# A change to a kernel

A Trainium2 kernel in raw Bass. Each change is traced through the code before it is run; then its result is given, and at the end why.

## The inputs

From the reference program:

~~~python
D_MODEL = 1024
BATCH = 1
SEQ = 512
DEPTH = 2
N_A = DEPTH // 2
N_B = DEPTH - N_A
HEAD_DIM = 64
MEM_LEN = 256
N_MEM_HEADS = 4
MEM_WIDTH = N_MEM_HEADS * HEAD_DIM
MIX_WIDTH = D_MODEL - MEM_WIDTH
CONV_CH = MIX_WIDTH
CONV_WIDTH = 31
N_FOX_HEADS = MIX_WIDTH // HEAD_DIM
D_FF = 2816
FFN_CONV_WIDTH = 3
BLOCK_Q = 128
RMS_EPS = 1e-6
LN_EPS = 1e-5
GRID_W = 64
CHUNK = 128
Q_BLOCK = 128
D_A = D_MODEL // 2
H_A = 8
HD_A = D_A // H_A
D_B = D_MODEL // 2
H_B = D_B // HEAD_DIM
KV_HEADS = 2
Q_PER_KV = H_B // KV_HEADS
D_KV = KV_HEADS * HEAD_DIM
ROPE_AXIS_DIM = HEAD_DIM // 2
ROPE_THETA = 10000.0
EPS = 1e-6
SPLITS = (D_A, D_A, D_A, D_B, D_KV, D_KV, D_B)
D_IN = sum(SPLITS)
D_MIX = D_A + D_B
_drawn_inputs = setup_inputs
def setup_inputs(seed=0):
    out = dict(first_inputs(seed))
    for name, value in second_inputs(seed + 1).items():
        if name != "x":
            out[name + "_2"] = value
    return out
def setup_inputs(seed=0):
    import zlib
    import numpy as np
    out = dict(_drawn_inputs(seed))
    spreads = {}
    factors = {'ln_b': 2.724, 'g_mem': 6.029, 'ln_a_b_2': 3.948, 'q_norm_g_2': 8.0, 'k_norm_g_2': 8.0}
    for name, (base, spread) in spreads.items():
        noise = np.random.default_rng([zlib.crc32(name.encode()), seed]).standard_normal(out[name].shape)
        drawn = base * np.exp(spread * noise) if base else spread * noise
        out[name] = __import__('jax').numpy.asarray(drawn.astype(out[name].dtype))
    for name, factor in factors.items():
        out[name] = (out[name] * factor).astype(out[name].dtype)
    return out
~~~

## The kernel

This version passes the check below. Parts that the changes do not touch are left out, as marked.

~~~python
from contextlib import ExitStack
import concourse.bass as bass
from concourse import mybir
P = 128
T = 512
TM = 256
D = 1024
KT = D // P
HD = 64
# ... lines 10 to 15 stand in the diff
UNIT = KT * P
SLOTS = 4
AHEAD = SLOTS - 1
N_FOX = 12
N_MEM = 4
# ... lines 21 to 30 left out
U_GLU = 0
U_QM0 = U_GLU + 2 * MT
U_MEM = U_QM0 + 2
U_OUT0 = U_MEM + 8
# ... lines 35 to 47 left out
    for first in (U_DN0, U_DN1):
# ... lines 49 to 66 left out
        self.sem, self.engine, self.n, self.at = sem, engine, 0, 0
    def did(self, ins):
        self.n += 1
        ins.then_inc(self.sem, 1)
        return ins
    def wait(self):
        self.engine.wait_ge(self.sem, self.at + self.n)
    def link(self, ins):
        self.did(ins)
        self.wait()
def two_blocks(nc, wstream, xT, memT, params, consts, rope, wsT, sbT, out):
# ... lines 78 to 81 left out
    MUL, ADD, SUB = ALU.mult, ALU.add, ALU.subtract
    ctx = ExitStack()
    with ctx:
        start = (nc.sbuf_base + 31) // 32 * 32
        cursor = [start]
        def put(name, shape, dt, at=None):
            size = 4 if dt != bf16 else 2
            for n in shape[1:]:
                size *= n
            size = (size + 31) // 32 * 32
            where = cursor[0] if at is None else at
            if at is None:
                cursor[0] += size
            return nc.alloc_sbuf_tensor_at(name, shape, dt, offset=where)
        x = put("x", [P, KT, T], f32)
        xs_hi = put("xs_hi", [P, KT, T], f32r)
        xs_lo = put("xs_lo", [P, KT, T], f32r)
# ... lines 99 to 107 left out
        prob = [put(f"prob{i}", [P, T], f32, fs_at + i * T * 4) for i in range(3)]
        sq = [t_g, t_v]
        chan_sum = put("chan_sum", [P, T], f32, fs_at)
        rstd_ln = put("rstd_ln", [P, T], f32, fs_at + (T + 8) * 4)
        rstd = put("rstd", [P, T], f32)
# ... lines 113 to 119 stand in the diff
        cst = put("cst", [P, 4 * P + 2], f32)
        par = put("par", [P, N_PARAMS], f32)
        ident_b = put("ident_b", [P, P], bf16)
        mask_b = put("mask_b", [P, P], bf16)
        h0 = cursor[0]
        def region():
            at = [h0]
            def take(name, shape, dt=f32):
                n = 4
                for m in shape[1:]:
                    n *= m
                t = put(name, shape, dt, at[0])
                at[0] += (n + 31) // 32 * 32
                assert at[0] <= h0 + 2 * FT * T * 4
                return t
            return take
        assert h0 + 2 * FT * T * 4 <= nc.sbuf_usable_end, (h0 + 2 * FT * T * 4, nc.sbuf_usable_end)
        ident, ones, rotm = cst[:, 0:P], cst[:, P:2 * P], cst[:, 2 * P:3 * P]
        mask = cst[:, 3 * P:4 * P]
        headsel = cst[:, 4 * P:4 * P + 2]
        def col(name, k=0):
            return par[:, PARAMS[name] + k:PARAMS[name] + k + 1]
        take = region()
        hid_hi = take("hid_hi", [P, FT, T], f32r)
        hid_lo = take("hid_lo", [P, FT, T], f32r)
        take = region()
        memx = take("memx", [P, KT, TM])
        mem_hi = take("mem_hi", [P, KT, TM], f32r)
        mem_lo = take("mem_lo", [P, KT, TM], f32r)
        glu = take("glu", [P, MT, T + CW - 1])
        conv = take("conv", [P, MT, T])
        qm0 = take("qm0", [P, 2, T])
        mem_kv0 = take("mem_kv0", [P, 4, TM])
        vm0 = take("vm0", [P, 2, TM])
        pt0 = [take(f"pt0_{i}", [P, 2, T]) for i in range(2)]
# ... lines 155 to 161 stand in the diff
        vst = [take(f"vst{i}", [P, T]) for i in range(2)]
        vf = take("vf", [P, QT, MIX])
        qm1 = take("qm1", [P, 2, T])
        vm1 = take("vm1", [P, 2, TM])
        pt1 = [take(f"pt1_{i}", [P, QT, T]) for i in range(2)]
        fl = [take(f"fl{i}", [P, T]) for i in range(4)]
        take = region()
        qk = take("qk", [P, 5, T])
# ... lines 170 to 184 left out
        bank = [ctx.enter_context(nc.psum_tensor(f"bank{i}", [P, T], f32)) for i in range(8)]
        acc = bank[0:2]
        b_stat, b_cast = bank[2], bank[3]
        b_s = [bank[0], bank[1], bank[4], bank[5]]
        b_t = bank[6:8]
        b_o = bank[2:4]
        b_vt = [bank[6], bank[7]]
        def sem(name):
            return ctx.enter_context(nc.semaphore(name))
        consts_in = sem("consts_in")
        params_in = sem("params_in")
        x_in = [sem("x_in0"), sem("x_in1")]
        mem_in = sem("mem_in")
# ... lines 198 to 201 left out
        unit_used = sem("unit_used")
        acc_free = sem("acc_free")
        consts_b = sem("consts_b")
        split_hi = sem("split_hi")
        split_lo = sem("split_lo")
        squared = sem("squared")
        sq_added = sem("sq_added")
        stat_up = sem("stat_up")
        stat_inv = sem("stat_inv")
        stat_root = sem("stat_root")
        cast_up = sem("cast_up")
        cast_down = sem("cast_down")
        x_new = sem("x_new")
        sum_up = sem("sum_up")
        dve_did = sem("dve_did")
# ... lines 217 to 223 stand in the diff
        s_cent = sem("s_cent")
        vt_up = sem("vt_up")
        vt_down = sem("vt_down")
        at_s = sem("at_s")
        at_max = sem("at_max")
# ... lines 229 to 232 left out
        at_pt = sem("at_pt")
# ... lines 234 to 260 left out
        def attention(name, heads, causal, q_of, k_of, v_of, pt, keys, gates, tile0, read):
# ... lines 262 to 265 left out
            a.i0 = sum(b.n for b in attentions)
# ... lines 267 to 270 left out
        def half(h):
            return slice(HD * (h % 2), HD * (h % 2) + HD)
        def mem_attention(name, qm, kv, vm, pt, read):
            return attention(
                name, N_MEM, False,
                lambda h, qt: qm[half(h), h // 2, qt * P:(qt + 1) * P],
# ... lines 277 to 283 stand in the diff
            lambda h, nk: kf[half(h), h // 2, 0:nk],
            lambda h, kt: vf[:, kt, h * HD:(h + 1) * HD], pt1, T, fl[3], 0,
            lambda p: (split_lo, KT * SP_YF + p + 1))
        att_m1 = mem_attention("m1", qm1, mem_kv1, vm1, pt1, lambda p: (split_lo, KT * SP_YF + MT + p + 1))
        att_g = [attention(
            f"gqa{l}", N_GQA, False,
            lambda h, qt: qk[half(h), h // 2, qt * P:(qt + 1) * P],
            lambda h, nk: qk[half(h), 4, 0:nk],
            lambda h, kt: vtok[:, kt, HD * (h % 2):HD * (h % 2) + HD], pt2, T, None, AT,
# ... lines 293 to 295 left out
        NORMS = [("x", KT, D, RMS_EPS), ("mem", KT, D, RMS_EPS), ("ln", MT, MIX, LN_EPS), ("f0", KT, D, RMS_EPS),
# ... lines 297 to 299 left out
        norm_at = {}
# ... lines 301 to 304 left out
        STATS = ["x", "mem", "ln", "f0", "b", "f1", "fin", "pre0", "qk0", "ln0", "post0", "pre1", "qk1", "ln1", "post1"]
        stat_no = {name: i for i, name in enumerate(STATS)}
        cast_no = {}
# ... lines 308 to 370 left out
        def _(act):
# ... lines 372 to 379 left out
            def high_for(step):
                u = step + AHEAD
                if u < UNITS:
                    high(u)
            def split(no, gain, source, ready=None):
                for k in range(KT):
                    if ready is not None:
                        ready(k)
                    kw = {} if gain is None else {"scale": col(gain, k)}
                    A(xs_hi[:, k, :], source(k), ACT.Copy, **kw).then_inc(split_hi, 1)
            def square(name, k, source):
                base = norm_at[name][1]
                if base + k >= 2:
                    act.wait_ge(sq_added, base + k - 1)
                A(sq[(base + k) % 2][:], source, ACT.Square).then_inc(squared, 1)
            def root(name):
# ... lines 396 to 403 stand in the diff
                    high_for(first + m)
                    act.wait_ge(acc_free, accs_before(first + m) + 1)
                    square(name, m, x[:, m, :])
            def attend(a, hook):
                pairs = a.heads // 2
                for i in range(a.n + 6):
                    if i < a.n:
                        nk = keys_of(a, i % QT)
                        b = a.i0 + i
                        act.wait_ge(at_max, b + 1)
                        if b >= 3:
                            act.wait_ge(at_t, b - 2)
                        A(prob[b % 3][:, 0:nk], b_s[b % 4][:, 0:nk], ACT.Exp, bias=nmax[:, b % 4:b % 4 + 1],
                          accum_out=rsum[:, b % 4:b % 4 + 1]).then_inc(at_exp, 1)
                    if i >= 13 and (i - 13) % 8 == 0 and (i - 13) // 8 < pairs:
                        hook((i - 13) // 8)
            def out_high(a):
                def hook(p):
                    act.wait_ge(at_o, 2 * (a.p0 + p) + 2)
                    A(xs_hi[:, a.tile0 + p, :], b_o[(a.p0 + p) % 2][:], ACT.Copy).then_inc(split_hi, 1)
                return hook
# ... lines 425 to 427 left out
            def ffn(l, up, dn, name):
# ... lines 429 to 431 left out
                with act.Fori(0, FT // 2) as g:
                    for j in range(2):
# ... lines 434 to 438 left out
                        for e, (src, dst) in enumerate(((u_g, t_g), (u_v, t_v))):
# ... lines 440 to 443 left out
                            A(dst[:], src[:, 2:T + 2], ACT.Identity, scale=par[:, bass.ds(ch * 3 + (w0 + 2), 1)],
                              bias=par[:, bass.ds(ch + b0, 1)]).then_inc(tap0, 1)
                        act.wait_ge(taps, n * 2 + 1)
                        A(t_g[:], t_g[:], ACT.Silu).then_inc(silu_g, 1)
                        act.wait_ge(h_mul, n + 1)
                        A(hid_hi[:, pair, :], t_g[:], ACT.Copy).then_inc(h_hi, 1)
                for m in range(KT):
                    for c in range(DOWN_PER_TILE):
                        high_for(dn + m * DOWN_PER_TILE + c)
                    act.wait_ge(acc_free, accs_before(dn) + m + 1)
                    square(name, m, x[:, m, :])
            act.wait_ge(params_in, 16)
# ... lines 456 to 497 stand in the diff
            ffn(0, U_UP0, U_DN0, "b")
            split(SP_KV, "g_kv", lambda k: x[:, k, :])
            root("b")
            for j in range(2 * MT + 1):
                high_for(U_KVF + j)
                if MT <= j - 1 < 2 * MT:
                    t = j - 1 - MT
                    values_down(VT_F + t, vf[:, :, t * P:(t + 1) * P],
                                b_vt[t % 2][:].rearrange("p (q c) -> p q c", c=P))
            act.wait_ge(unit_used, U_Q)
            split(SP_Q, "g_mix1", lambda k: x[:, k, :])
            F = slice(0, N_FOX)
            act.wait_ge(acc_free, accs_before(U_Q))
            A(fl[1][F, :], fl[0][F, :], ACT.Abs, bias=par[F, PARAMS["b_f"]:PARAMS["b_f"] + 1]).then_inc(f_act, 1)
# ... lines 512 to 527 left out
            for l in range(2):
                u0 = U_IN2 + l * L2_UNITS
                a0 = accs_before(u0)
                for k in range(KT):
# ... lines 532 to 537 left out
                    A(xs_hi[:, k, :], x[:, k, :], ACT.Copy, scale=col(f"pre_g{l}", k)).then_inc(split_hi, 1)
                    square(f"pre{l}", k, x[:, k, :])
                root(f"pre{l}")
                for j in range(IN2_UNITS):
                    high_for(u0 + j)
                    act.wait_ge(acc_free, a0 + j + 1)
                    if j < 5:
# ... lines 545 to 551 stand in the diff
                    if j == 11:
# ... lines 553 to 559 stand in the diff
                            act.wait_ge(s_norm, MT + AT * l + t + 1)
                            A(va[:, t, :], va[:, t, :], ACT.Identity, scale=col(f"lna_g{l}", t),
                              bias=col(f"lna_b{l}", t)).then_inc(s_act, 1)
                    if j in (17, 18):
                        for c in (2 * (j - 17), 2 * (j - 17) + 1):
                            act.wait_ge(tok_up, QT * l + c + 1)
                            A(va_tok[:, c, :], b_vt[c % 2][:], ACT.Copy).then_inc(tok_down, 1)
                    if 14 <= j < 18:
                        A(ga[j % 2][:], ga[j % 2][:], ACT.Silu).then_inc(ga_silu, 1)
                    if 18 <= j:
                        A(gb[:, j - 18, :], gb[:, j - 18, :], ACT.Silu).then_inc(gb_silu, 1)
# ... lines 571 to 585 left out
        def _(dve):
# ... lines 587 to 591 left out
            def scaled(dst, u, width=T, by=None, factor=None):
                src = take_acc(u, accs_before(u))
                by = rstd if by is None else by
                p = dst.shape[0]
                if factor is None:
                    V.tensor_tensor(dst, src[0:p, 0:width], by[0:p, 0:width], MUL).then_inc(acc_free, 1)
                else:
                    V.scalar_tensor_tensor(out=dst, in0=src[0:p, 0:width], scalar=factor, in1=by[0:p, 0:width],
                                           op0=MUL, op1=MUL).then_inc(acc_free, 1)
# ... lines 601 to 606 left out
            def add_square(name, k, first_waits=True):
                base = norm_at[name][1]
                dve.wait_ge(squared, base + k + 1)
                src = sq[(base + k) % 2][:]
                if k == 0:
                    V.tensor_copy(sq_sum[:], src).then_inc(sq_added, 1)
                else:
                    dve.wait_ge(sq_added, base + k)
                    V.tensor_tensor(sq_sum[:], sq_sum[:], src, ADD).then_inc(sq_added, 1)
            def invert(name):
                n = stat_no[name]
                if name[:2] == "qk":
                    w, channels, eps = 40, HD, EPS_2
                else:
                    w = QT
                    _, _, channels, eps = NORMS[norm_at[name][0]]
# ... lines 623 to 632 stand in the diff
                dve.wait_ge(cast_down, cast_no[name] + 1)
            def residual(first, name):
                for m in range(KT):
                    u = first + m
                    src = take_acc(u, accs_before(u))
                    V.tensor_tensor(x[:, m, :], x[:, m, :], src[:], ADD).then_inc(acc_free, 1)
                    add_square(name, m)
            def attend(a, hook):
                pairs = a.heads // 2
                for i in range(a.n + 6):
                    if i < a.n:
                        nk = keys_of(a, i % QT)
                        b = a.i0 + i
                        dve.wait_ge(at_s, b + 1)
                        if b >= 4:
                            dve.wait_ge(at_exp, b - 3)
                        V.tensor_reduce(nmax[:, b % 4:b % 4 + 1], b_s[b % 4][:, 0:nk], AX.X, ALU.max,
                                        negate=True).then_inc(at_max, 1)
                    if 1 <= i <= a.n:
                        b = a.i0 + i - 1
                        dve.wait_ge(at_exp, b + 1)
                        if b >= 4:
                            dve.wait_ge(at_p, b - 3)
                        V.reciprocal(rinv[:, b % 4:b % 4 + 1], rsum[:, b % 4:b % 4 + 1]).then_inc(at_inv, 1)
                    if 2 <= i <= a.n + 1:
                        j = i - 2
                        h, qt = j // QT, j % QT
                        nt = keys_of(a, qt) // P
                        b = a.i0 + j
                        dve.wait_ge(at_t, b + 1)
                        if qt == 0 and h >= 2:
                            dve.wait_ge(at_o, 2 * a.p0 + h - 1)
                        V.tensor_copy(a.pt[h % 2][:, 0:nt, qt * P:(qt + 1) * P],
                                      b_t[b % 2][:, 0:nt * P].rearrange("p (k q) -> p k q", q=P)).then_inc(at_pt, 1)
                    if i >= 13 and (i - 13) % 8 == 0 and (i - 13) // 8 < pairs:
                        hook((i - 13) // 8)
# ... lines 669 to 676 stand in the diff
            def ffn(l, up, dn, name):
                acc0 = accs_before(up)
                pairs0 = l * FT
                w0 = PARAMS[f"w_dw_f{l}"]
                own.link(V.memset(u_g[:, 0:2], 0.0))
                V.memset(u_v[:, 0:2], 0.0).then_inc(h_lo, 1)
                dve.wait_ge(h_lo, pairs0 + l + 1)
                with dve.Fori(0, FT // 2) as g:
                    for j in range(2):
                        pair = g * 2 + j
                        n = g * 2 + (pairs0 + j)
                        for e, dst in enumerate((u_g, u_v)):
                            dve.wait_ge(unit_used, g * 4 + (up + 2 * j + e + 1))
                            V.tensor_tensor(dst[:, 2:T + 2], acc[(acc0 + e) % 2][:], rstd[:], MUL).then_inc(acc_free, 1)
                        for e, (src, dst) in enumerate(((u_g, t_g), (u_v, t_v))):
                            ch = pair + e * FT
                            dve.wait_ge(tap0, n * 2 + (e + 1))
                            V.scalar_tensor_tensor(out=dst[:], in0=src[:, 1:1 + T],
                                                   scalar=par[:, bass.ds(ch * 3 + (w0 + 1), 1)], in1=dst[:],
                                                   op0=MUL, op1=ADD).then_inc(tap_mid, 1)
                            dve.wait_ge(tap_mid, n * 2 + (e + 1))
                            V.scalar_tensor_tensor(out=dst[:], in0=src[:, 0:T],
                                                   scalar=par[:, bass.ds(ch * 3 + w0, 1)], in1=dst[:],
                                                   op0=MUL, op1=ADD).then_inc(taps, 1)
                        dve.wait_ge(taps, n * 2 + 2)
                        dve.wait_ge(silu_g, n + 1)
                        V.tensor_tensor(t_g[:], t_g[:], t_v[:], MUL).then_inc(h_mul, 1)
                        dve.wait_ge(h_hi, n + 1)
                        V.tensor_tensor(hid_lo[:, pair, :], t_g[:], hid_hi[:, pair, :].bitcast(f32),
                                        SUB).then_inc(h_lo, 1)
                for m in range(KT):
                    dve.wait_ge(unit_used, dn + (m + 1) * DOWN_PER_TILE)
# ... lines 709 to 760 stand in the diff
                    V.scalar_tensor_tensor(out=src[:, t, :], in0=b_vt[1][:], scalar=-1.0 / (n * P), in1=src[:, t, :],
                                           op0=MUL, op1=ADD).then_inc(s_cent, 1)
            def partial_sum(src, n, last):
                own.link(V.tensor_tensor(chan_sum[:], src[:, 0, :], src[:, 1, :], ADD))
                for t in range(2, n):
                    if t < n - 1:
# ... lines 767 to 773 stand in the diff
            invert("ln")
            spread("ln", rstd_ln)
# ... lines 776 to 783 stand in the diff
            spread("f0", rstd)
            ffn(0, U_UP0, U_DN0, "b")
            split(SP_KV, "g_kv", lambda k: x[:, k, :])
            invert("b")
            spread("b", rstd)
            for t in range(MT):
                scaled(kf[:, t, :], U_KVF + t)
            for t in range(MT):
# ... lines 792 to 796 left out
            dve.wait_ge(acc_free, accs_before(U_Q))
# ... lines 798 to 910 left out
        def _(pe):
# ... lines 912 to 916 left out
            def unit(u, a, hi=xs_hi, lo=xs_lo, width=T, first=None, hook=None, g=0, first_sem=None):
                slot = u % SLOTS
                pe.wait_ge(unit_lo, g * SLOTS + (u + 1))
                if a >= 2:
                    pe.wait_ge(acc_free, g * SLOTS + (a - 1))
                for k in range(KT):
                    if first is not None:
                        pe.wait_ge(split_lo if first_sem is None else first_sem, first + k + 1)
                    last = products(acc[a % 2][:, 0:width], slot, k, hi[:, k, :], lo[:, k, :], k == 0, k == KT - 1)
                    if k == 3 and hook is not None:
                        hook()
                last.then_inc(unit_used, 1)
            def stat(name, src=sq_sum, tiles=QT):
                _, base = norm_at[name]
                count = NORMS[norm_at[name][0]][1]
                pe.wait_ge(sq_added, base + count)
                n = stat_no[name]
                if n:
                    pe.wait_ge(stat_inv, n)
                for q in range(tiles):
                    last = MM(b_stat[:, q:q + 1], src[:, q * P:(q + 1) * P], ones[:, 0:1], start=True, stop=True)
# ... lines 938 to 948 stand in the diff
                if no >= 2:
                    pe.wait_ge(vt_down, no - 1)
                b = b_vt[0 if no >= VT_C0 else no % 2 if no < VT_F else (no - VT_F) % 2]
                for q in range(parts):
                    last = nc.tensor.transpose(b[:, q * P:(q + 1) * P], src[:, q * P:(q + 1) * P], ident)
                last.then_inc(vt_up, 1)
            def attend(a):
                def scores(i):
                    b = a.i0 + i
# ... lines 958 to 961 left out
                    dst = b_s[b % 4][:, 0:nk]
                    last = MM(dst, a.q_of(h, qt), a.k_of(h, nk), start=True, stop=not a.causal)
                    if a.causal:
                        MM(dst, ident[0:N_FOX, h:h + 1].to_broadcast([N_FOX, P]), a.gates[0:N_FOX, 0:nk],
                           start=False, stop=False)
                        last = MM(b_s[b % 4][:, nk - P:nk], ident_b[:], mask_b[:], start=False, stop=True)
# ... lines 968 to 1000 left out
            def ffn(l, up, dn, name, no):
                a0 = accs_before(up)
                for j in range(4):
                    hook = None
                    if j == 0:
                        hook = lambda: stat(name)
                    if j == 1:
                        hook = lambda: cast(name)
# ... lines 1009 to 1014 left out
                with pe.Fori(0, 2) as g:
                    for m in range(4):
                        pe.wait_ge(acc_free, g * 4 + (a0 + m - 1))
                        for c in range(DOWN_PER_TILE):
                            u = dn + m * DOWN_PER_TILE + c
                            pe.wait_ge(unit_lo, g * (4 * DOWN_PER_TILE) + (u + 1))
                            for k in range(KT):
                                t = c * KT + k
                                if t < FT:
                                    last = products(acc[(a0 + m) % 2][:], u % SLOTS, k, hid_hi[:, t, :],
# ... lines 1025 to 1047 stand in the diff
                unit(U_OUT0 + m, accs_before(U_OUT0 + m))
            ffn(0, U_UP0, U_DN0, "f0", SP_F0)
            for j in range(2 * MT + 1):
                unit(U_KVF + j, accs_before(U_KVF + j), first=KT * SP_KV if j == 0 else None,
                     hook=(lambda: stat("b")) if j == 0 else (lambda: cast("b")) if j == 1 else None)
                if j > MT:
                    t = j - 1 - MT
                    pe.wait_ge(acc_free, accs_before(U_KVF + MT + t) + 1)
# ... lines 1056 to 1058 left out
            pe.wait_ge(acc_free, accs_before(U_OUT1))
# ... lines 1060 to 1074 left out
            for l in range(2):
                u0 = U_IN2 + l * L2_UNITS
                a0 = accs_before(u0)
                for j in range(IN2_UNITS):
                    unit(u0 + j, a0 + j, first=KT * (SP_C0, SP_C1)[l] if j == 0 else None,
                         hook=(lambda: stat(f"pre{l}")) if j == 0 else (lambda: cast(f"pre{l}")) if j == 1 else None)
                    if 6 <= j < 11:
# ... lines 1082 to 1085 left out
                        MM(b_s[2 + t % 2][:], rotm, qk[:, t, :], start=True, stop=True).then_inc(rot_up, 1)
                    if j == 7:
                        n = stat_no[f"qk{l}"]
                        pe.wait_ge(q_sq, 5 * (l + 1))
                        pe.wait_ge(stat_inv, n)
                        for t in range(5):
                            for q in range(QT):
                                c = 2 * (t * QT + q)
                                last = MM(b_stat[:, c:c + 2], sq_qk[:, t, q * P:(q + 1) * P], headsel,
                                          start=True, stop=True)
                        last.then_inc(stat_up, 1)
                    if j == 8:
                        pe.wait_ge(acc_free, a0 + 6)
# ... lines 1099 to 1111 stand in the diff
                        MM(b_vt[1][:], ones, chan_sum[:], start=True, stop=True).then_inc(sum_up, 1)
                    if j == 12:
                        stat(f"ln{l}")
                    if j == 14:
                        cast(f"ln{l}")
                    if j in (16, 17):
                        pe.wait_ge(s_act, AT * (l + 1))
                        pe.wait_ge(vt_down, VT_C0 + l + 1)
                        for c in (2 * (j - 16), 2 * (j - 16) + 1):
# ... lines 1121 to 1123 left out
                            for t in range(AT):
                                last = nc.tensor.transpose(b_vt[c % 2][:, t * P:(t + 1) * P],
# ... lines 1126 to 1186 left out
    def put(name, v):
        v = np.asarray(v)
        if v.ndim == 1:
            v = v[:, None]
        n = v.shape[0] // P
        v = v.reshape(n, P, -1).transpose(1, 0, 2).reshape(P, -1)
        cols[:, PARAMS[name]:PARAMS[name] + v.shape[1]] = v
# ... lines 1194 to 1259 left out
~~~

## The check

Each version is built for the chip and then run in the instruction-level simulator with its race detector on. The run must end, and the outputs must be finite and agree with the reference within bounds. A version can fail by a data race, a semaphore race, a deadlock, NaN or inf, wrong values, a read of memory that it has not written, or a refusal by the build. The simulator fills memory that was never written with NaN and refuses most reads of bytes that still belong to an earlier tile.

## Change 1, to the kernel above

~~~diff
--- before.py
+++ after.py
@@ -10,6 +10,8 @@
 MIX = 768
 MT = MIX // P
 CW = 31
+PE_TAPS = 8
+DVE_TAPS = CW - PE_TAPS
 DFF = 2816
 FT = DFF // P
 QT = T // P
@@ -113,7 +115,9 @@
         sq_sum = put("sq_sum", [P, T], f32)
         mem_kv1 = put("mem_kv1", [P, 4, TM], f32)
         small = put("small", [P, 64], f32)
+        small_m = put("small_m", [P, 64], f32)
         small_r = put("small_r", [P, 64], f32)
+        small_t = put("small_t", [P, 64], f32)
         nmax = put("nmax", [P, 4], f32)
         rsum = put("rsum", [P, 4], f32)
         rinv = put("rinv", [P, 4], f32)
@@ -155,7 +159,10 @@
         sqm = [take(f"sqm{i}", [P, TM]) for i in range(2)]
         sqm_sum = take("sqm_sum", [P, TM])
         rstd_m = take("rstd_m", [P, TM])
-        gate = take("gate", [P, T])
+        gate = [take(f"gate{i}", [P, T]) for i in range(2)]
+        x_norm = [take(f"x_norm{i}", [P, T]) for i in range(2)]
+        diag = take("diag", [P, PE_TAPS, P])
+        conv_b = take("conv_b", [P, T])
         take = region()
         qf = take("qf", [P, MT, T])
         kf = take("kf", [P, MT, T])
@@ -217,7 +224,13 @@
         act_did = sem("act_did")
         memsplit_hi = sem("memsplit_hi")
         memsplit_lo = sem("memsplit_lo")
-        a_gate = sem("a_gate")
+        x_normed = sem("x_normed")
+        mem_normed = sem("mem_normed")
+        glu_ok = sem("glu_ok")
+        diag_ok = sem("diag_ok")
+        conv_up = sem("conv_up")
+        conv_down = sem("conv_down")
+        root_ok = sem("root_ok")
         s_sum = sem("s_sum")
         s_norm = sem("s_norm")
         s_act = sem("s_act")
@@ -277,7 +290,7 @@
                 lambda h, nk: kv[half(h), h // 2, 0:nk],
                 lambda h, kt: vm[:, kt, h * HD:(h + 1) * HD], pt, TM, None, MT, read)
         (SP_A, SP_YA, SP_F0, SP_KV, SP_Q, SP_YF, SP_F1, SP_C0, SP_YC0, SP_C1, SP_YC1) = range(11)
-        att_m0 = mem_attention("m0", qm0, mem_kv0, vm0, pt0, lambda p: (split_lo, KT * SP_YA + p + 1))
+        att_m0 = mem_attention("m0", qm0, mem_kv0, vm0, pt0, lambda p: (split_lo, KT * SP_YA + MT + p + 1))
         att_f = attention(
             "fox", N_FOX, True,
             lambda h, qt: qf[half(h), h // 2, qt * P:(qt + 1) * P],
@@ -396,8 +409,6 @@
                 n = stat_no[name]
                 w = 40 if name[:2] == "qk" else 2 if name == "mem" else QT
                 act.wait_ge(stat_inv, n + 1)
-                if n:
-                    act.wait_ge(cast_up, cast_no[name])
                 A(small_r[:, 0:w], small[:, 0:w], ACT.Sqrt).then_inc(stat_root, 1)
             def residual(first, name):
                 for m in range(KT):
@@ -456,42 +467,69 @@
             for k in range(KT):
                 if k % 4 == 0:
                     act.wait_ge(x_in[k // 4], 16)
-                A(xs_hi[:, k, :], x[:, k, :], ACT.Copy, scale=col("g_mix0", k)).then_inc(split_hi, 1)
                 square("x", k, x[:, k, :])
                 if k in (1, 3, 5):
                     high(k // 2)
+            root("x")
+            for k in range(KT):
+                act.wait_ge(x_normed, k + 1)
+                A(xs_hi[:, k, :], x_norm[k % 2][:], ACT.Copy).then_inc(split_hi, 1)
             act.wait_ge(consts_in, 16)
             A(ident_b[:], ident, ACT.Copy).then_inc(consts_b, 1)
             A(mask_b[:], mask, ACT.Copy).then_inc(consts_b, 1)
-            root("x")
-            act.wait_ge(mem_in, 16)
+            def conv_share(t):
+                act.wait_ge(conv_up, t + 1)
+                A(conv[:, t, :], b_s[2 + t % 2][:], ACT.Identity, bias=col("b_dw_a", t)).then_inc(conv_down, 1)
             for t in range(MT):
-                for e in range(2):
-                    high_for(2 * t + e)
-                act.wait_ge(acc_free, 2 * t + 2)
-                A(gate[:], gate[:], ACT.Sigmoid, bias=col("b_glu", MT + t)).then_inc(a_gate, 1)
-            for u in range(U_QM0, U_MEM):
-                high_for(u)
-            for k in range(KT):
-                A(mem_hi[:, k, :], memx[:, k, :], ACT.Copy, scale=col("g_mem", k)).then_inc(memsplit_hi, 1)
-                base = norm_at["mem"][1]
-                act.wait_ge(sq_added, base + k - 1)
-                A(sqm[k % 2][:], memx[:, k, :], ACT.Square).then_inc(squared, 1)
-            root("mem")
-            for u in range(U_MEM, U_OUT0):
-                high_for(u)
+                high_for(2 * t)
+                act.wait_ge(unit_used, 2 * t + 1)
+                A(glu[:, t, CW - 1:], acc[0][:], ACT.Identity, bias=col("b_glu", t)).then_inc(acc_free, 1)
+                if t:
+                    conv_share(t - 1)
+                for tap in range(PE_TAPS):
+                    ins = A(diag[:, tap, :], ident, ACT.Copy, scale=col("w_dw_a", t * CW + DVE_TAPS + tap))
+                ins.then_inc(diag_ok, 1)
+                high_for(2 * t + 1)
+                act.wait_ge(unit_used, 2 * t + 2)
+                if t >= 2:
+                    act.wait_ge(glu_ok, t - 1)
+                A(gate[t % 2][:], acc[1][:], ACT.Sigmoid, bias=col("b_glu", MT + t)).then_inc(acc_free, 1)
+                if t == 3:
+                    act.wait_ge(mem_in, 16)
+                    for k in range(KT):
+                        act.wait_ge(sq_added, norm_at["mem"][1] + k - 1)
+                        A(sqm[k % 2][:], memx[:, k, :], ACT.Square).then_inc(squared, 1)
+                if t == 4:
+                    root("mem")
+                if t == 5:
+                    for k in range(KT):
+                        act.wait_ge(mem_normed, k + 1)
+                        A(mem_hi[:, k, :], memx[:, k, :], ACT.Copy).then_inc(memsplit_hi, 1)
+            for j in range(2):
+                high_for(U_QM0 + j)
+                act.wait_ge(unit_used, U_QM0 + j + 1)
+                A(qm0[:, j, :], acc[j % 2][:], ACT.Copy, scale=HD ** -0.5).then_inc(acc_free, 1)
+                if j == 0:
+                    conv_share(MT - 1)
+            for j in range(8):
+                high_for(U_MEM + j)
+                act.wait_ge(unit_used, U_MEM + j + 1)
+                dst = mem_kv0 if j < 4 else mem_kv1
+                A(dst[:, j % 4, :], acc[j % 2][:, 0:TM], ACT.Copy).then_inc(acc_free, 1)
+                if j == 4:
+                    for t in range(MT):
+                        act.wait_ge(s_cent, t + 1)
+                        square("ln", t, conv[:, t, :])
+                if j == 6:
+                    root("ln")
             for t in range(2):
                 values_down(VT_M0 + t, vm0[:, :, t * P:(t + 1) * P],
                             b_vt[t][:, 0:TM].rearrange("p (k c) -> p k c", c=P))
-            attend(att_m0, out_high(att_m0))
-            for t in range(MT):
-                act.wait_ge(s_cent, t + 1)
-                square("ln", t, conv[:, t, :])
-            root("ln")
             for t in range(MT):
                 act.wait_ge(s_norm, t + 1)
                 own.link(A(conv[:, t, :], conv[:, t, :], ACT.Silu, scale=col("ln_g", t), bias=col("ln_b", t)))
                 A(xs_hi[:, t, :], conv[:, t, :], ACT.Copy).then_inc(split_hi, 1)
+            attend(att_m0, out_high(att_m0))
             residual(U_OUT0, "f0")
             split(SP_F0, "g_ffn0", lambda k: x[:, k, :])
             root("f0")
@@ -545,7 +583,7 @@
                         A(sq_qk[:, j, :], qk[:, j, :], ACT.Square).then_inc(q_sq, 1)
                         A(qk[:, j, :], qk[:, j, :], ACT.Copy,
                           scale=col(f"qn{l}" if j < 4 else f"kn{l}")).then_inc(q_gain, 1)
-                    if j == 8:
+                    if j == 7:
                         root(f"qk{l}")
                     if j == 9:
                         values_down(VT_C0 + l, vtok[:].rearrange("p q c -> p (q c)"), b_vt[0][:])
@@ -553,7 +591,7 @@
                         for t in range(AT):
                             act.wait_ge(s_cent, MT + AT * l + t + 1)
                             square(f"ln{l}", t, va[:, t, :])
-                    if j == 13:
+                    if j == 12:
                         root(f"ln{l}")
                     if j == 15:
                         for t in range(AT):
@@ -623,10 +661,15 @@
                 if name == "mem":
                     w = 2
                 dve.wait_ge(stat_up, n + 1)
-                if n >= 1:
-                    dve.wait_ge(stat_root, n)
-                own.link(V.tensor_scalar(small[:, 0:w], b_stat[:, 0:w], 1.0 / channels, eps, MUL, ADD))
-                V.reciprocal(small[:, 0:w], small[:, 0:w]).then_inc(stat_inv, 1)
+                if n:
+                    dve.wait_ge(cast_up, cast_no[name])
+                own.link(V.tensor_scalar(small_m[:, 0:w], b_stat[:, 0:w], 1.0 / channels, eps, MUL, ADD))
+                V.reciprocal(small[:, 0:w], small_m[:, 0:w]).then_inc(stat_inv, 1)
+                dve.wait_ge(stat_root, n + 1)
+                own.link(V.tensor_tensor(small_t[:, 0:w], small_r[:, 0:w], small_r[:, 0:w], MUL))
+                own.link(V.tensor_tensor(small_t[:, 0:w], small_t[:, 0:w], small_m[:, 0:w], MUL))
+                own.link(V.tensor_scalar(small_t[:, 0:w], small_t[:, 0:w], -0.5, 1.5, MUL, ADD))
+                V.tensor_tensor(small[:, 0:w], small_r[:, 0:w], small_t[:, 0:w], MUL).then_inc(root_ok, 1)
             def spread(name, dst, width=T):
                 dve.wait_ge(cast_up, cast_no[name] + 1)
                 V.tensor_copy(dst[:, 0:width], b_cast[:, 0:width]).then_inc(cast_down, 1)
@@ -669,8 +712,7 @@
             def out_low(a, no):
                 def hook(p):
                     k = a.tile0 + p
-                    first = p if a.tile0 == 0 or no == SP_YA else a.tile0 + p
-                    dve.wait_ge(split_hi, KT * no + first + 1)
+                    dve.wait_ge(split_hi, KT * no + k + 1)
                     V.tensor_tensor(xs_lo[:, k, :], b_o[(a.p0 + p) % 2][:], xs_hi[:, k, :].bitcast(f32),
                                     SUB).then_inc(split_lo, 1)
                 return hook
@@ -709,52 +751,6 @@
                     V.tensor_tensor(x[:, m, :], x[:, m, :], acc[(accs_before(dn) + m) % 2][:],
                                     ADD).then_inc(acc_free, 1)
                     add_square(name, m)
-            dve.wait_ge(params_in, 16)
-            dve.wait_ge(x_in[0], 16)
-            dve.wait_ge(x_in[1], 16)
-            for t in range(MT):
-                V.memset(glu[:, t, 0:CW - 1], 0.0).then_inc(dve_did, 1)
-                own.n += 1
-            for k in range(KT):
-                dve.wait_ge(split_hi, KT * SP_A + k + 1)
-                V.scalar_tensor_tensor(out=xs_lo[:, k, :], in0=x[:, k, :], scalar=col("g_mix0", k),
-                                       in1=xs_hi[:, k, :].bitcast(f32), op0=MUL, op1=SUB).then_inc(split_lo, 1)
-                add_square("x", k)
-            invert("x")
-            spread("x", rstd)
-            own.wait()
-            for t in range(MT):
-                u = U_GLU + 2 * t
-                scaled(glu[:, t, CW - 1:], u)
-                scaled(gate[:], u + 1)
-                dve.wait_ge(a_gate, t + 1)
-                own.link(V.scalar_tensor_tensor(out=glu[:, t, CW - 1:], in0=glu[:, t, CW - 1:],
-                                                scalar=col("b_glu", t), in1=gate[:], op0=ADD, op1=MUL))
-                own.link(V.tensor_scalar(conv[:, t, :], glu[:, t, 0:T], col("w_dw_a", t * CW), col("b_dw_a", t),
-                                         MUL, ADD))
-                for tap in range(1, CW):
-                    own.link(V.scalar_tensor_tensor(out=conv[:, t, :], in0=glu[:, t, tap:tap + T],
-                                                    scalar=col("w_dw_a", t * CW + tap), in1=conv[:, t, :],
-                                                    op0=MUL, op1=ADD))
-            for j in range(2):
-                scaled(qm0[:, j, :], U_QM0 + j, factor=HD ** -0.5)
-            for k in range(KT):
-                dve.wait_ge(memsplit_hi, k + 1)
-                V.scalar_tensor_tensor(out=mem_lo[:, k, :], in0=memx[:, k, :], scalar=col("g_mem", k),
-                                       in1=mem_hi[:, k, :].bitcast(f32), op0=MUL, op1=SUB).then_inc(memsplit_lo, 1)
-                base = norm_at["mem"][1]
-                dve.wait_ge(squared, base + k + 1)
-                if k == 0:
-                    V.tensor_copy(sqm_sum[:], sqm[k % 2][:]).then_inc(sq_added, 1)
-                else:
-                    dve.wait_ge(sq_added, base + k)
-                    V.tensor_tensor(sqm_sum[:], sqm_sum[:], sqm[k % 2][:], ADD).then_inc(sq_added, 1)
-            invert("mem")
-            spread("mem", rstd_m, TM)
-            for j in range(8):
-                dst = mem_kv0 if j < 4 else mem_kv1
-                scaled(dst[:, j % 4, :], U_MEM + j, TM, rstd_m)
-            attend(att_m0, out_low(att_m0, SP_YA))
             def layer_norm(name, base, src, n):
                 dve.wait_ge(sum_up, base[0] + 1)
                 for t in range(n):
@@ -767,7 +763,72 @@
                         own.link(V.tensor_tensor(chan_sum[:], chan_sum[:], src[:, t, :], ADD))
                     else:
                         V.tensor_tensor(chan_sum[:], chan_sum[:], src[:, t, :], ADD).then_inc(s_sum, 1)
-            partial_sum(conv, MT, None)
+            dve.wait_ge(params_in, 16)
+            dve.wait_ge(x_in[0], 16)
+            dve.wait_ge(x_in[1], 16)
+            for t in range(MT):
+                own.did(V.memset(glu[:, t, 0:CW - 1], 0.0))
+            for k in range(KT):
+                add_square("x", k)
+            invert("x")
+            spread("x", rstd)
+            for k in range(KT + 1):
+                if k < KT:
+                    if k >= 2:
+                        dve.wait_ge(split_lo, k - 1)
+                    V.scalar_tensor_tensor(out=x_norm[k % 2][:], in0=x[:, k, :], scalar=col("g_mix0", k), in1=rstd[:],
+                                           op0=MUL, op1=MUL).then_inc(x_normed, 1)
+                if k:
+                    dve.wait_ge(split_hi, k)
+                    V.tensor_tensor(xs_lo[:, k - 1, :], x_norm[(k - 1) % 2][:], xs_hi[:, k - 1, :].bitcast(f32),
+                                    SUB).then_inc(split_lo, 1)
+            def conv_tile(t):
+                dve.wait_ge(acc_free, 2 * t + 2)
+                V.tensor_tensor(glu[:, t, CW - 1:], glu[:, t, CW - 1:], gate[t % 2][:], MUL).then_inc(glu_ok, 1)
+                dve.wait_ge(glu_ok, t + 1)
+                own.link(V.tensor_scalar(conv_b[:], glu[:, t, 0:T], col("w_dw_a", t * CW), None, MUL))
+                for tap in range(1, DVE_TAPS):
+                    if tap == 3:
+                        dve.wait_ge(conv_down, t + 1)
+                    dst = conv[:, t, :] if tap % 2 and tap > 2 else conv_b[:]
+                    if tap > 3:
+                        dve.wait_ge(dve_did, own.n - 1)
+                    elif tap != 3:
+                        own.wait()
+                    own.did(V.scalar_tensor_tensor(out=dst, in0=glu[:, t, tap:tap + T],
+                                                   scalar=col("w_dw_a", t * CW + tap), in1=dst, op0=MUL, op1=ADD))
+                own.wait()
+                own.link(V.tensor_tensor(conv[:, t, :], conv[:, t, :], conv_b[:], ADD))
+                if t == 0:
+                    own.link(V.tensor_copy(chan_sum[:], conv[:, 0, :]))
+                elif t < MT - 1:
+                    own.link(V.tensor_tensor(chan_sum[:], chan_sum[:], conv[:, t, :], ADD))
+                else:
+                    V.tensor_tensor(chan_sum[:], chan_sum[:], conv[:, t, :], ADD).then_inc(s_sum, 1)
+            def mem_low(k):
+                dve.wait_ge(memsplit_hi, k + 1)
+                V.tensor_tensor(mem_lo[:, k, :], memx[:, k, :], mem_hi[:, k, :].bitcast(f32),
+                                SUB).then_inc(memsplit_lo, 1)
+            for t in range(MT):
+                conv_tile(t)
+                if t == 2:
+                    for k in range(KT):
+                        base = norm_at["mem"][1]
+                        dve.wait_ge(squared, base + k + 1)
+                        if k == 0:
+                            V.tensor_copy(sqm_sum[:], sqm[k % 2][:]).then_inc(sq_added, 1)
+                        else:
+                            dve.wait_ge(sq_added, base + k)
+                            V.tensor_tensor(sqm_sum[:], sqm_sum[:], sqm[k % 2][:], ADD).then_inc(sq_added, 1)
+                if t == 3:
+                    invert("mem")
+                if t == 4:
+                    spread("mem", rstd_m, TM)
+                    for k in range(KT):
+                        V.scalar_tensor_tensor(out=memx[:, k, :], in0=memx[:, k, :], scalar=col("g_mem", k),
+                                               in1=rstd_m[:], op0=MUL, op1=MUL).then_inc(mem_normed, 1)
+                    for k in range(KT):
+                        mem_low(k)
             layer_norm("ln", (0,), conv, MT)
             for t in range(MT):
                 add_square("ln", t)
@@ -776,8 +837,9 @@
             for t in range(MT):
                 V.tensor_tensor(conv[:, t, :], conv[:, t, :], rstd_ln[:], MUL).then_inc(s_norm, 1)
             for t in range(MT):
-                dve.wait_ge(split_hi, KT * SP_YA + 2 + t + 1)
+                dve.wait_ge(split_hi, KT * SP_YA + t + 1)
                 V.tensor_tensor(xs_lo[:, t, :], conv[:, t, :], xs_hi[:, t, :].bitcast(f32), SUB).then_inc(split_lo, 1)
+            attend(att_m0, out_low(att_m0, SP_YA))
             residual(U_OUT0, "f0")
             split(SP_F0, "g_ffn0", lambda k: x[:, k, :])
             invert("f0")
@@ -938,11 +1000,11 @@
                 last.then_inc(stat_up, 1)
             def cast(name, tiles=QT):
                 c = cast_no[name]
-                pe.wait_ge(stat_root, stat_no[name] + 1)
+                pe.wait_ge(root_ok, stat_no[name] + 1)
                 if c:
                     pe.wait_ge(cast_down, c)
                 for q in range(tiles):
-                    last = MM(b_cast[:, q * P:(q + 1) * P], small_r[:, q:q + 1].to_broadcast([P, P]), ident,
+                    last = MM(b_cast[:, q * P:(q + 1) * P], small[:, q:q + 1].to_broadcast([P, P]), ident,
                               start=True, stop=True)
                 last.then_inc(cast_up, 1)
             def values_up(no, src, parts):
@@ -1025,23 +1087,40 @@
                                                     hid_lo[:, t, :], t == 0, t == FT - 1)
                             last.then_inc(unit_used, 1)
             pe.wait_ge(consts_in, 16)
+            stat("x")
+            cast("x")
             for j in range(2 * MT + 2):
-                unit(j, j, first=KT * SP_A if j == 0 else None,
-                     hook=(lambda: stat("x")) if j == 0 else (lambda: cast("x")) if j == 1 else None)
-            stat("mem", sqm_sum, 2)
+                unit(j, j, first=KT * SP_A if j == 0 else None)
+                if j >= 2 and j % 2 == 0:
+                    t = j // 2 - 1
+                    pe.wait_ge(glu_ok, t + 1)
+                    pe.wait_ge(diag_ok, t + 1)
+                    if t >= 2:
+                        pe.wait_ge(conv_down, t - 1)
+                    for tap in range(PE_TAPS):
+                        last = MM(b_s[2 + t % 2][:], diag[:, tap, :],
+                                  glu[:, t, DVE_TAPS + tap:DVE_TAPS + tap + T], start=tap == 0, stop=tap == PE_TAPS - 1)
+                    last.then_inc(conv_up, 1)
+                if j == 9:
+                    stat("mem", sqm_sum, 2)
+                if j == 11:
+                    cast("mem", 2)
             for j in range(8):
                 unit(U_MEM + j, accs_before(U_MEM + j), mem_hi, mem_lo, TM, first=0 if j == 0 else None,
-                     hook=(lambda: cast("mem", 2)) if j == 0 else None, first_sem=memsplit_lo)
+                     first_sem=memsplit_lo)
+                if j == 3:
+                    pe.wait_ge(s_sum, 1)
+                    MM(b_vt[1][:], ones, chan_sum[:], start=True, stop=True).then_inc(sum_up, 1)
+                if j == 5:
+                    stat("ln")
             pe.wait_ge(acc_free, accs_before(U_OUT0))
+            cast("ln")
+            pe.wait_ge(s_cent, MT)
             for t in range(2):
                 values_up(VT_M0 + t, mem_kv0[:, 2 + t, :], 2)
             pe.wait_ge(vt_down, VT_M0 + 2)
+            pe.wait_ge(cast_down, cast_no["ln"] + 1)
             attend(att_m0)
-            pe.wait_ge(s_sum, 1)
-            pe.wait_ge(at_pt, att_m0.i0 + att_m0.n)
-            MM(b_vt[1][:], ones, chan_sum[:], start=True, stop=True).then_inc(sum_up, 1)
-            stat("ln")
-            cast("ln")
             pe.wait_ge(at_exp, att_m0.i0 + att_m0.n)
             pe.wait_ge(split_lo, KT * (SP_YA + 1))
             for m in range(KT):
@@ -1099,13 +1178,13 @@
                         values_up(VT_C0 + l, vch, QT)
                     if 9 <= j < 14:
                         t = j - 9
-                        pe.wait_ge(stat_root, stat_no[f"qk{l}"] + 1)
+                        pe.wait_ge(root_ok, stat_no[f"qk{l}"] + 1)
                         pe.wait_ge(cast_down, cast_no[f"qk{l}"] + t)
                         for q in range(QT):
                             for h in range(2):
                                 c = 2 * (t * QT + q) + h
                                 last = MM(b_cast[HD * h:HD * (h + 1), q * P:(q + 1) * P],
-                                          small_r[:, c:c + 1].to_broadcast([P, HD]), ident, start=True, stop=True)
+                                          small[:, c:c + 1].to_broadcast([P, HD]), ident, start=True, stop=True)
                         last.then_inc(cast_up, 1)
                     if j == 10:
                         pe.wait_ge(s_sum, 2 + l)
~~~

### Trace

1. The diff, hunk by hunk:
   - Constants `PE_TAPS = 8`, so `DVE_TAPS = 23`.
   - `small_m` and `small_t`, 256 bytes per partition each.
   - First region: two `gate`, two `x_norm`, `diag`, `conv_b`.
   - Semaphores: `a_gate` goes; `x_normed`, `mem_normed`, `glu_ok`, `diag_ok`, `conv_up`, `conv_down`, `root_ok` come.
   - `att_m0` read count moves by MT.
   - `root` drops its `cast_up` wait.
   - The ACT opening is rewritten: x split, GLU, diagonal weights, memory, LN before attention. Roots in the later loop move from 8 to 7 and 13 to 12.
   - `invert` gains a Newton step and a wait on `stat_root`.
   - `out_low` uses k.
   - DVE opening rewritten.
   - PE `cast` reads `small` after `root_ok`. The PE opening does eight taps in banks 4 and 5, and LN statistics during the memory units.

2. Space. First region: memx, mem_hi, mem_lo 24576; glu 6*542*4 = 13008, padded 13024; conv 12288; qm0 4096; mem_kv0 4096; vm0 2048; pt0 8192; sqm 2048; sqm_sum and rstd_m 2048; gate 4096; x_norm 4096; diag 4096; conv_b 2048. The sum is 86752, under the cap 2*22*512*4 = 90112. The fixed area grows by 512 bytes; its total includes omitted lines and cannot be formed.

3. Does the x split race? DVE writes `x_norm[k % 2]` after `dve.wait_ge(split_lo, k - 1)`. At k=2 buffer 0 is reused: split_lo 1 says DVE's subtraction of tile 0 finished, and that subtraction waited split_hi 1, so ACT's read finished too. At k=7, split_lo 6 covers tile 5 in the same buffer. The subtraction reads DVE's own write only after ACT answered `x_normed`. `rstd` is fenced by the `cast_down` wait in `spread`. PE runs `stat("x")` and `cast("x")` before unit 0, so no cycle arises.

4. `invert`. `small_m` is linked before `V.reciprocal(small, small_m)`. ACT reads `small` and raises stat_root; DVE waits n+1, links three steps, and overwrites `small` with r(1.5-0.5mr²), a right Newton step. The next writer of `small` waits `cast_up` for all earlier casts, so PE has read it. Can ACT overwrite `small_r` early? Its next Sqrt waits the next stat_inv, which follows that `cast_up` wait, and each cast waited `root_ok`, raised by the last reader of `small_r`. This closes the removed ACT wait.

5. GLU tiles. ACT waits unit_used 2t+1, writes glu from acc[0], then gate from acc[1], raising acc_free to 2t+2. DVE waits that count before multiplying. Gate reuse at t=2 waits glu_ok 1, the tile-0 multiply; at t=5 it waits 4, tile 3. The 30 zero columns are counted in `own.n`, and the first `own.link` in `invert("x")` waits for them, so PE's columns 23 to 29 are written and ordered through `glu_ok`.

6. Diag and banks. `conv_share(t - 1)` waits conv_up t before diag is rewritten, so PE has finished with the one diag buffer. PE writes `b_s[2 + t % 2]`, banks 4 and 5; at t>=2 it waits conv_down t-1, the previous read of that bank. acc is banks 0 and 1, statistics 2 and 3. Tap columns 23..30 match weight columns `DVE_TAPS + tap`; start and stop cover eight matmuls.

7. Does the two-accumulator chain read stale data? The Trainium skill's VectorE page warns that the pipeline drain does not make a same-engine read-after-write safe. Taps 1 and 2 use `conv_b` with full waits. Tap 3 starts on `conv` after conv_down, needing nothing from tap 2. Tap 4 waits `own.n - 1`, which includes tap 2, its predecessor on conv_b; tap 5's count includes tap 3. It ends at tap 22 on conv_b, and `own.wait()` precedes the sum. VectorE is strict FIFO by the TensorE page, and one engine alone raises `dve_did`.

8. Is there a cycle at t=0? DVE stops at tap 3 for conv_down 1. ACT gives it in t=1 after unit_used 3; PE unit 2 needs acc_free 1, given. PE then needs glu_ok 1 and diag_ok 1, both already due. For t=5, ACT shares after QM0 unit 12 (unit_used 13), and PE's j=12 does tap group 5. No cycle.

9. Memory norm. ACT squares at the end of t=3, after `conv_share(2)`; DVE adds them after tile 2. PE j=9 stat needs sq_added 16, reachable because j=8 already required glu_ok 4. `invert("mem")` after tile 3 needs stat_root 2; ACT t=4 reaches root with unit_used 10 and glu_ok 3. PE j=10 waits glu_ok 5, which follows that invert. PE j=11 casts on root_ok 2. DVE normalises after tile 4, whose conv_down 5 ACT gave early in t=5; ACT then waits mem_normed. `mem_low` answers memsplit_hi, so memx has no open hazard.

10. LN. PE at memory j=3 waits s_sum 1 and sums into bank 7. ACT at j=4 raises acc_free 19 before waiting s_cent, so units 18 to 20 are not blocked. PE j=5 takes stat ln; unit 20 follows, then ACT j=6 roots on stat_inv 3. `cast("ln")` follows acc_free 22, which needs only ACT's j=7. No cycle. `high_for` runs 0..21, then residual continues at 22.

11. Attention overlap. `prob` shares bytes with `chan_sum` and `rstd_ln`. ACT reaches `attend` only after s_norm 6, hence after those reads. PE waits `s_cent` MT before reusing bank 7, and cast_down of ln before banks 2 and 3 become `b_o`. Split counts: LN takes 9..14, attention 15 and 16; `out_low` waits 8+k+1 with k=6,7, and the `read` lambda adds MT. The lambda and order agree. The removed at_pt wait guarded the sum that moved away.

12. Later loops. ACT root qk at j=7 waits acc_free a0+8 first; PE's qk statistics follow unit 7. The matching DVE `invert` lines are left out; the earlier root suits a DVE that now waits on it. For ln, PE stat at 12 and root at 12 agree, with squares at 11. The cast of qk waits root_ok before reading `small`.

13. acc_free changes owner from ACT to DVE: PE waits 22 before the output units, and DVE increments only after those, so the increments are ordered. New ACT operands are fp32 PSUM or SBUF and legal; the f32 diag matmul reads SBUF only.

14. Nothing printed fails. The riskiest access is the single `diag` rewritten each tile, closed by `act.wait_ge(conv_up, t + 1)`. The remaining risk is the unprinted DVE loop around `invert("qk…")`, where a blocking wait could deadlock. A pass is forecast.

Verdict before the run: it passes the check (chance of passing: 80 in 100).

### Result

The version passed the check.

## Why change 1 passed

A near version deadlocked:

~~~text
DeadlockException: Deadlock detected!
simulate(): machine quiescent with 15 timeline(s) still parked — deadlock:
  Core 0: DVE waits for PE, PE waits for DVE.
  The program has branches, so an instruction said to be still to come may never run.
  Core 0: DVE is stuck at I-2828 (EventSemaphore, just before kernel.py:665): stat_up (Sem119) is 1 and must be
~~~

From that version to this one:

~~~diff
--- before.py
+++ after.py
@@ -502,4 +502,8 @@
                 if t == 4:
                     root("mem")
+                if t == 5:
+                    for k in range(KT):
+                        act.wait_ge(mem_normed, k + 1)
+                        A(mem_hi[:, k, :], memx[:, k, :], ACT.Copy).then_inc(memsplit_hi, 1)
             for j in range(2):
                 high_for(U_QM0 + j)
@@ -508,7 +512,4 @@
                 if j == 0:
                     conv_share(MT - 1)
-            for k in range(KT):
-                act.wait_ge(mem_normed, k + 1)
-                A(mem_hi[:, k, :], memx[:, k, :], ACT.Copy).then_inc(memsplit_hi, 1)
             for j in range(8):
                 high_for(U_MEM + j)
@@ -583,5 +584,5 @@
                         A(qk[:, j, :], qk[:, j, :], ACT.Copy,
                           scale=col(f"qn{l}" if j < 4 else f"kn{l}")).then_inc(q_gain, 1)
-                    if j == 8:
+                    if j == 7:
                         root(f"qk{l}")
                     if j == 9:
@@ -591,5 +592,5 @@
                             act.wait_ge(s_cent, MT + AT * l + t + 1)
                             square(f"ln{l}", t, va[:, t, :])
-                    if j == 13:
+                    if j == 12:
                         root(f"ln{l}")
                     if j == 15:
@@ -820,11 +821,11 @@
                             dve.wait_ge(sq_added, base + k)
                             V.tensor_tensor(sqm_sum[:], sqm_sum[:], sqm[k % 2][:], ADD).then_inc(sq_added, 1)
+                if t == 3:
                     invert("mem")
-                if t == 3:
+                if t == 4:
                     spread("mem", rstd_m, TM)
                     for k in range(KT):
                         V.scalar_tensor_tensor(out=memx[:, k, :], in0=memx[:, k, :], scalar=col("g_mem", k),
                                                in1=rstd_m[:], op0=MUL, op1=MUL).then_inc(mem_normed, 1)
-                if t == 4:
                     for k in range(KT):
                         mem_low(k)
~~~

The likeliest break is the ring between DVE and PE around the memory statistics. DVE waits inside `invert("mem")`, `dve.wait_ge(stat_up, n + 1)` with n=1, for PE's `stat("mem", sqm_sum, 2)`, which PE issues only after `j == 9`. Before that, at j=8, PE takes t=3 and waits `pe.wait_ge(glu_ok, t + 1)`, that is 4, and DVE raises that count inside `conv_tile(3)`. So `invert("mem")` must come after `conv_tile(3)`, and `if t == 3:` puts it there.

The near version ran it in the `t == 2` block. DVE then held glu_ok at 3 while PE at j=8 wanted 4. The message fits exactly: DVE stuck, stat_up at 1, DVE waiting for PE and PE for DVE. PE's own wait is not named; glu_ok 4 is likely.

The same rule places `spread`: it needs the cast after j=11, and PE at j=10 wants glu_ok 5 from `conv_tile(4)`, so `if t == 4:` is right. In the near version `spread` stood at t=3, which would close a second ring (not run).

The deciding rule comes from the code: each engine's stream is in order, so a wait never ends if the awaited engine cannot reach its answer without a line that stands after that wait.

On a chip. No chip run of this version is shown, and a pass in the simulator leaves that open.

The trace in hindsight. The forecast was right. Step 9 decided it: stat needs sq_added 16, j=8 needs glu_ok 4, `invert("mem")` after tile 3, and j=10's glu_ok 5 after that invert. It only implied that `spread` must follow `conv_tile(4)`. Recounted: 86752 against 90112 bytes in step 2, acc_free 19 and 22 in step 10, split counts 9..14 then 15 and 16 in step 11. Step 12 rested on the left-out DVE lines for qk; the pass settles that doubt for the simulator, as it does the unformed fixed-area total of step 2 for the build.

To carry over. When a statistics step is interleaved into a software pipeline on several in-order engines, find the loop trip at which the other engine issues the awaited step, and check that every earlier wait of that engine is fed before the new wait.
